# A change to a kernel

A Trainium2 kernel in Tile. Each change is traced through the code before it is run; then its result is given, and at the end why.

## The inputs

From the reference program:

~~~python
D_MODEL = 2048
BATCH = 1
SEQ = 1024
DEPTH = 1
GRID_W = 64
CTX_LEN = 256
N_MIXERS = 2
N_HEADS = 16
HEAD_DIM = D_MODEL // N_HEADS
NA_MAX_ROWS = 8
NA_COLS = 16
CONV_WIDTH = 3
N_EXPERTS = 16
EC_FACTOR = 2
D_FF_EXPERT = D_MODEL // 2
N_MOD = 6
RMS_EPS = 1e-6
NEG_INF = -1e30
N_CONV_LAYERS = (DEPTH + N_MIXERS - 1) // N_MIXERS
N_NA_LAYERS = DEPTH // N_MIXERS
kernel_name = "hybrid_shortconv_natten_ecmoe_dit"
_drawn_inputs = setup_inputs
def setup_inputs(seed: int = 0) -> dict:
    key = jax.random.key(seed)
    ks = jax.random.split(key, 20)
    D, F, E = D_MODEL, D_FF_EXPERT, N_EXPERTS
    nrm = jax.random.normal
    return {
        'x': nrm(ks[0], (BATCH, SEQ, D), jnp.float32),
        'c': nrm(ks[1], (BATCH, D), jnp.float32),
        'ctx': nrm(ks[2], (BATCH, CTX_LEN, D), jnp.float32),
        'c_ctx': nrm(ks[3], (D,), jnp.float32),
        'w_ada': nrm(ks[4], (DEPTH, D, N_MOD * D), jnp.float32) * (0.5 * D ** -0.5),
        'b_ada': nrm(ks[5], (DEPTH, N_MOD * D), jnp.float32) * 0.01,
        'norm_g': 1.0 + 0.02 * nrm(ks[6], (DEPTH, 2, D), jnp.float32),
        'conv_w_in': nrm(ks[7], (N_CONV_LAYERS, D, 3 * D), jnp.float32) * D ** -0.5,
        'conv_w': nrm(ks[8], (N_CONV_LAYERS, CONV_WIDTH, D), jnp.float32) * CONV_WIDTH ** -0.5,
        'conv_w_out': nrm(ks[9], (N_CONV_LAYERS, D, D), jnp.float32) * D ** -0.5,
        'attn_w_qkv': nrm(ks[10], (N_NA_LAYERS, D, 3 * D), jnp.float32) * D ** -0.5,
        'attn_w_out': nrm(ks[11], (N_NA_LAYERS, D, D), jnp.float32) * D ** -0.5,
        'attn_rpb': 0.1 * nrm(ks[12], (N_NA_LAYERS, N_HEADS, 2 * NA_MAX_ROWS - 1, 2 * NA_COLS - 1), jnp.float32),
        'w_router': nrm(ks[13], (DEPTH, D, E), jnp.float32) * D ** -0.5,
        'w1': nrm(ks[14], (DEPTH, E, D, F), jnp.float32) * D ** -0.5,
        'w3': nrm(ks[15], (DEPTH, E, D, F), jnp.float32) * D ** -0.5,
        'w2': nrm(ks[16], (DEPTH, E, F, D), jnp.float32) * F ** -0.5,
        'final_g': 1.0 + 0.02 * nrm(ks[17], (D,), jnp.float32),
    }
def setup_inputs(seed=0):
    import zlib
    import numpy as np
    out = dict(_drawn_inputs(seed))
    spreads = {}
    factors = {'b_ada': 3.645, 'norm_g': 3.933, 'final_g': 2.823}
    for name, (base, spread) in spreads.items():
        noise = np.random.default_rng([zlib.crc32(name.encode()), seed]).standard_normal(out[name].shape)
        drawn = base * np.exp(spread * noise) if base else spread * noise
        out[name] = __import__('jax').numpy.asarray(drawn.astype(out[name].dtype))
    for name, factor in factors.items():
        out[name] = (out[name] * factor).astype(out[name].dtype)
    return out
~~~

## The kernel

This version passes the check below. Parts that the changes do not touch are left out, as marked.

~~~python
from contextlib import ExitStack
import concourse.bass as bass
import concourse.tile as tile
from concourse import mybir
from concourse._compat import with_exitstack
F32 = mybir.dt.float32
F32R = mybir.dt.float32r
BF16 = mybir.dt.bfloat16
I32 = mybir.dt.int32
AF = mybir.ActivationFunctionType
OP = mybir.AluOpType
AX = mybir.AxisListType
P = 128
N = 1024
D = 2048
E = 16
F = 1024
CAP = 128
NC_ = N // P
# ... lines 20 to 27 stand in the diff
def hybrid_layer(ctx: ExitStack, tc: tile.TileContext, x, c, w_ada, b_ada, norm_g, w_in, w_conv, w_out,
                 w_router, w1, w3, w2, final_g, out):
    nc = tc.nc
# ... lines 31 to 46 stand in the diff
        return psum.tile([P, 512], F32, name="tr", tag="tr", bufs=2)
    mm = nc.tensor.matmul
    def v3(t, b=128):
        return t.rearrange("p (a b) -> p a b", b=b)
    def split(raw, hi=None, lo=None):
        hi = part("hi") if hi is None else hi
        lo = part("lo") if lo is None else lo
        nc.scalar.copy(hi, raw)
        nc.vector.tensor_sub(lo, raw, hi.bitcast(F32))
        return hi, lo
# ... lines 57 to 62 left out
    before = consts.tile([P, P], BF16, name="before")
    nc.vector.tensor_scalar(before, iot, 0.0, None, op0=OP.is_gt)
    ones_b = consts.tile([P, P], BF16, name="ones_b")
    nc.vector.memset(ones_b, 1.0)
    ones = consts.tile([P, 1], F32, name="ones")
    nc.vector.memset(ones, 1.0)
    ones_row = consts.tile([1, P], F32, name="ones_row")
    nc.vector.memset(ones_row, 1.0)
    mhalf = consts.tile([P, 1], F32, name="mhalf")
    nc.vector.memset(mhalf, -0.5)
    slot_ids = iot
# ... lines 74 to 80 stand in the diff
    nc.scalar.dma_start(rows[96:128], dram(b_ada, 0, [P, 32], [1, P]))
    wr = consts.tile([P, KD, E], F32, name="wr")
    nc.scalar.dma_start(wr, dram(w_router, 0, [E, P], [P * E, KD], [1, E]))
    cols = consts.tile([P, P], F32, name="cols")
    silu_c = consts.tile([P, KD], F32, name="silu_c")
    ng1, ng2 = cols[:, 16:32], cols[:, 32:48]
    ba1 = cols[:, 96:112]
# ... lines 88 to 94 stand in the diff
        ps = tr_bank()
        nc.tensor.transpose(ps[:, :P], rows, ident)
        nc.vector.tensor_copy(cols, ps[:, :P])
        nc.scalar.activation(silu_c, cols[:, 0:16], AF.Silu)
        nc.vector.tensor_scalar(cols[:, 112:128], cols[:, 112:128], 1.0, None, op0=OP.add)
        ps = tr_bank()
        nc.tensor.transpose(ps[:, :16], rows2, ident[:16, :16])
        nc.vector.tensor_copy(fgc, ps[:, :16])
    g2c = consts.tile([P, KD], F32, name="g2c")
    def spread(dst, col, b):
        ps = tr_bank()
        for i in range(4):
            nc.tensor.transpose(ps[:, i * P:(i + 1) * P], col[:, 4 * b + i:4 * b + i + 1].to_broadcast([P, P]), ident)
        nc.scalar.copy(dst, ps)
    G1 = consts.tile([P, KD], F32, name="G1")
# ... lines 110 to 209 stand in the diff
        nc.vector.tensor_scalar(v, v, 1.0 / D, EPS, op0=OP.mult, op1=OP.add)
        rsqrt(ss[:, c_, 3:4], v)
    def x_scale(c_):
# ... lines 213 to 229 stand in the diff
    columns()
    x_scale(0)
    for c_ in range(NC_):
        if c_ + 2 < NC_:
            x_stats(c_ + 2)
# ... lines 235 to 352 stand in the diff
    wo_n = [0, 0]
    def wo_load():
        i = wo_n[0]
# ... lines 356 to 362 stand in the diff
    def wo_split():
        i = wo_n[1]
        if i >= len(wo_seq):
            return
        wo[wo_seq[i]] = split(wraw.pop(i))
# ... lines 368 to 370 left out
    def z_load(pt, i):
        c0, n = PARTS[pt]
        t = slot(name="zraw")[:, :zk(pt) * n * P]
        nc.sync.dma_start(v3(t, n * P), zd[i * zk(pt):(i + 1) * zk(pt), :, c0 * P:(c0 + n) * P]
                          .rearrange("k p t -> p k t"))
        zraw[pt, i] = t
    def z_split(pt, i):
        raw = zraw.pop((pt, i))
        w = zk(pt) * PARTS[pt][1] * P
        if pt == 0 and i == 0:
            hi, lo = own("xg", F32R, "hi"), own("xg", F32R, "lo")
        else:
            hi, lo = slot(F32R, "hi"), slot(F32R, "lo")
        zhl[pt, i] = split(raw, hi[:, :w], lo[:, :w])
    def x_load(pt, q):
        c0, n = PARTS[pt]
        xq_t[pt, q] = []
        for i in range(0, n, 2):
            m = min(2, n - i)
            t = slot(name="xq")[:, :m * 512]
            nc.sync.dma_start(v3(t, 512), dram(x, (c0 + i) * P * D + q * 512, [D, P], [P * D, m], [1, 512]))
            xq_t[pt, q].append(t)
    pre = []
    for kp in range(7):
        pre.append((lambda kp=kp: z_load(0, kp)))
        if kp:
            pre.append((lambda kp=kp: z_split(0, kp - 1)))
        if kp in (1, 2, 3, 4):
            pre.append(wo_load)
        if kp in (4, 5):
# ... lines 401 to 439 stand in the diff
    rbias_row = consts.tile([1, E], F32, name="rbias_row")
    ps = tr_bank()
    for k in range(KD):
        mm(ps[:1, :E], S2[:, k:k + 1], wr[:, k], start=k == 0, stop=k == KD - 1)
    nc.vector.tensor_copy(rbias_row, ps[:1, :E])
    def spread_bias():
        ps = tr_bank()
        mm(ps[:, :E], ones_row, rbias_row, start=True, stop=True)
        nc.vector.tensor_copy(rbias, ps[:, :E])
    g1b = [own("y", name="g1b") for _ in range(2)]
    for i in range(2):
        nc.gpsimd.dma_start(g1b[i], mods[:, i * 1024:(i + 1) * 1024].to_broadcast([P, 1024]))
    x1d = [scratch.tile([N, 1024], F32, name=f"x1d{i}") for i in range(2)]
    accd = [scratch.tile([N, 1024], F32, name=f"accd{i}") for i in range(2)]
    def out_mm(bank, pt, i, q, k):
        kz, n = zk(pt), PARTS[pt][1]
        zh, zl = zhl[pt, k // kz]
        wh, wl = wo[pt, q, k // 2]
        zs = slice((k % kz) * n * P + i * P, (k % kz) * n * P + (i + 1) * P)
        ws = slice((k % 2) * 512, (k % 2 + 1) * 512)
        mm(bank, zh[:, zs], wh[:, ws], start=k == 0, stop=False)
        mm(bank, zh[:, zs], wl[:, ws], start=False, stop=False)
        mm(bank, zl[:, zs], wh[:, ws], start=False, stop=k == KD - 1)
    ss2 = consts.tile([P, NC_, 4], F32, name="ss2")
    r2 = consts.tile([P, NC_], F32, name="r2")
    aff = consts.tile([P, NC_, E], F32, name="aff")
# ... lines 466 to 468 left out
    def part_of(ch):
        pt = 0 if ch < 3 else 1 if ch < 6 else 2
        return pt, ch - PARTS[pt][0]
    def xblock(ch, q):
# ... lines 473 to 484 stand in the diff
        for dst in (x1d, accd):
            for i in range(0, n, 2):
                m = min(2, n - i)
                r0 = (c0 + i) * P
                nc.gpsimd.dma_start(dst[q // 2][r0:r0 + m * P, (q % 2) * 512:(q % 2 + 1) * 512]
                                    .rearrange("(c p) d -> p c d", p=P),
                                    v3(xq_t[pt, q][i // 2], 512))
    def out_transpose(ch, q):
        xq = xblock(ch, q)
# ... lines 494 to 500 stand in the diff
        pt, i0 = part_of(ch)
        if pt not in lbank:
            lbank[pt] = acc_bank()
        for i in range(4):
            k = 4 * q + i
            mm(lbank[pt][:, i0 * E:(i0 + 1) * E], xT[:, i * P:(i + 1) * P], wrp[:, k],
               start=i0 == 0 and k == 0, stop=k == KD - 1, skip_group_check=True)
    log_todo = []
    def router_step():
        if log_todo:
            out_logits(*log_todo.pop(0))
        if todo:
            t = todo.pop(0)
# ... lines 514 to 557 left out
        while key not in wo:
# ... lines 559 to 562 left out
    def out_part(pt, hooks):
        c0, n = PARTS[pt]
        kz = zk(pt)
        for q in range(4):
# ... lines 567 to 570 left out
            bk = [acc_bank() for _ in range(n)]
# ... lines 572 to 621 left out
    def down_chunks(e):
        for hf in range(2):
            for k in range(KF):
                chunks.append((w2, e * F * D + k * P * D + hf * 1024, D, False))
# ... lines 626 to 632 left out
    down_chunks(E - 1)
    def is_nat(i):
        return chunks[i][3]
# ... lines 636 to 647 stand in the diff
    def c_split():
        i = nsplit[0]
        if i >= len(chunks):
            return
        if not is_nat(i):
            chl[i] = split(craw.pop(i))
        nsplit[0] += 1
    rows_e, rank_ps, rank_n = {}, {}, {}
    def rank_rows(e, c0, c1):
        if c0 == 0:
            rows_e[e] = slot(name="arow")
        for b in range(c0 // 4, (c1 + 3) // 4):
            lo, hi = max(c0, 4 * b), min(c1, 4 * b + 4)
            ps = tr_bank()
            for ch in range(lo, hi):
                nc.tensor.transpose(ps[:, (ch - 4 * b) * P:(ch - 4 * b + 1) * P],
                                    aff[:, ch, e:e + 1].to_broadcast([P, P]), ident)
            nc.scalar.copy(rows_e[e][:, lo * P:hi * P], ps[:, (lo - 4 * b) * P:(hi - 4 * b) * P])
    def rank_part(e, src, t0, t1):
        if e not in rank_ps:
            rank_ps[e] = acc_bank()
# ... lines 669 to 675 stand in the diff
        if t1 > m:
            nc.vector.tensor_scalar(g[:, m * P:t1 * P], row[:, m * P:t1 * P], a, None, op0=OP.is_le)
        own = t0 <= src < t1
        if own:
            nc.vector.scalar_tensor_tensor(g[:, N:N + P], row[:, src * P:(src + 1) * P], a, before,
                                           op0=OP.is_equal, op1=OP.mult)
        todo_mm = [(t, g[:, t * P:(t + 1) * P]) for t in range(t0, t1)]
        if own:
            todo_mm.append((src, g[:, N:N + P]))
        def count():
            for t, w in todo_mm:
                mm(ps[:, t:t + 1], w, ones_b[:, :1], start=rank_n[e] == 0, stop=True, skip_group_check=True)
                rank_n[e] += 1
        rank_todo.append(count)
    rank_todo = []
# ... lines 691 to 704 stand in the diff
    for i, f in enumerate(top_rounds(0)):
        hooks.setdefault((1 + i // 8, 2 * (i % 8)), []).append(f)
    out_part(1, hooks)
    hooks = {(0, 1): [lambda: rms2(1)], (0, 12): [lambda: softmax(1)], (1, 0): [lambda: rank_rows(0, 0, 6)]}
    for c_ in range(6):
        hooks.setdefault((1, 2 * c_ + 2), []).append(lambda c_=c_: rank_part(0, c_, 0, 6))
        hooks.setdefault((1, 2 * c_ + 4), []).insert(0, rank_flush)
    for i, f in enumerate(top_rounds(1)):
        hooks.setdefault((2 + i // 9, 1 + i % 9), []).append(f)
    for q in range(4):
        for k in range(1, 16, 2):
            hooks.setdefault((q, k), []).append(lambda q=q, k=k: prefetch(1 if k % 4 == 3 else q // 3,
                                                                         K1 + max(0, 2 * (4 * q + k // 4 - 12))))
    aux = consts.tile([P, NC_, E, 6], F32R, name="aux")
# ... lines 719 to 740 left out
        ps = tr_bank()
# ... lines 742 to 746 left out
    def place_2():
        pt = tr_bank()
# ... lines 749 to 753 left out
        for m in range(2):
            mm(pf4[:, m], before, ge[:, m], start=True, stop=False)
            for t in range(1, NC_):
                mm(pf4[:, m, t:], ones_b, ge[:, m, :NC_ - t], start=False, stop=t == NC_ - 1)
        nb = need[:, None, :].to_broadcast([P, NC_, E])
# ... lines 759 to 763 left out
        nc.vector.scalar_tensor_tensor(pos_all, pos_all, 1.0, sel, op0=OP.add, op1=OP.mult)
        nc.vector.tensor_scalar(pos_all, pos_all, -1.0, None, op0=OP.add)
    info, xg, oh_t = {}, {}, {}
    def select(e):
        if e == 0:
# ... lines 769 to 775 stand in the diff
            nc.vector.tensor_tensor(v3(oh)[:, 4 * b:4 * b + 4], slot_ids[:, None, :].to_broadcast([P, 4, P]),
                                    pos[:, 4 * b:4 * b + 4, None].to_broadcast([P, 4, P]), op=OP.is_equal)
            for k in range(4 * b, 4 * b + 4):
                mm(ps[:, :6], oh[:, k * P:(k + 1) * P], aux[:, k, e], start=k == 0, stop=k == NC_ - 1)
        inf = mp.tile([P, 4], F32, name="inf", bufs=4)
        idx = mp.tile([P, 1], I32, name="idx", bufs=4)
# ... lines 782 to 785 left out
    def half_rows(name):
        return own(name)
    def gather(e):
        idx = info[e][1]
        xg[e] = [half_rows("xg") for _ in range(2)]
        for hf in range(2):
# ... lines 792 to 800 left out
    def xe_part(e, b, quick=False):
# ... lines 802 to 805 left out
        t, hi, lo = xe[e][b // 2]
        g = xg[e][b // 2]
        ps = tr_bank()
# ... lines 809 to 824 left out
        for i in range(4):
            k = 4 * b + i
            s = slice((k % 8) * P, (k % 8 + 1) * P)
            nc.scalar.activation(t[:, s], ps[:, i * P:(i + 1) * P], AF.Identity, bias=S2[:, k:k + 1],
                                 scale=G2[:, k:k + 1])
        s = slice((b % 2) * 512, (b % 2 + 1) * 512)
        split(t[:, s], hi[:, s], lo[:, s])
    def use_chunk(i, banks, sf, sh, sl, first, last):
        if is_nat(i):
            w = craw.pop(i)
            for b in range(2):
                mm(banks[b], sf, w[:, b * 512:(b + 1) * 512], start=first, stop=last)
            return
        wh, wl = chl.pop(i)
        for w, a, f, l in ((wh, sh, first, False), (wl, sh, False, False), (wh, sl, False, last)):
            for b in range(2):
# ... lines 841 to 847 stand in the diff
            nc.vector.tensor_mul(hm[:, s], ub[b], hm[:, s])
        hmid[e] = hm
    def hid_part(e, b):
        if b == 0:
            hT2[e] = (slot(F32R, "hh"), slot(F32R, "hl"))
        hh, hl = hT2[e]
        hm = hmid[e]
        ps = tr_bank()
        for i in range(4):
            nc.tensor.transpose(ps[:, i * P:(i + 1) * P], hm[:, (4 * b + i) * P:(4 * b + i + 1) * P], ident)
        s = slice(b * 512, (b + 1) * 512)
        nc.scalar.copy(hh[:, s], ps)
# ... lines 860 to 866 stand in the diff
        while nsplit[0] <= min(i + SL, len(chunks) - 1):
            c_split()
        for _ in range(2):
            if nload[0] - i < kcap(i):
                c_load()
        return i
    def seg_up(e, hooks):
        ab = [acc_bank() for _ in range(2)]
        ub = [acc_bank() for _ in range(2)]
        for k in range(KD):
            t, xh, xl = xe[e][k // 8]
            s = slice((k % 8) * P, (k % 8 + 1) * P)
            for bk in (ab, ub):
# ... lines 880 to 884 left out
    def seg_down(e, hooks, emit):
        hh, hl = hT2[e]
        for hf in range(2):
# ... lines 888 to 895 left out
    def y_evac(e, hf, yb):
        y = half_rows("y")
        for b in range(2):
            s = slice(b * 512, (b + 1) * 512)
            nc.vector.scalar_tensor_tensor(y[:, s], yb[b], info[e][0][:, 2:3], g2b[hf][:, s], op0=OP.mult, op1=OP.mult)
        return y
    def down_scatter(e, hooks):
        def emit(hf, yb):
            y = y_evac(e, hf, yb)
            nc.gpsimd.indirect_dma_start(out=accd[hf][:, :],
                                         out_offset=bass.IndirectOffsetOnAxis(ap=info[e][1][:, :1], axis=0),
                                         in_=y, in_offset=None, compute_op=OP.add)
        seg_down(e, hooks, emit)
    rank_rows(0, 6, 8)
    for c_ in (6, 7, 0, 1, 2, 3, 4, 5):
        rank_part(0, c_, 0 if c_ > 5 else 6, 8)
# ... lines 912 to 918 stand in the diff
        c_split()
# ... lines 920 to 926 stand in the diff
        h = {k: [] for k in range(KD)}
        if e < E:
            h[8].append(lambda: select(e))
# ... lines 930 to 933 left out
    h = {k: [] for k in range(KD)}
# ... lines 935 to 937 left out
    for i, f in enumerate(rounds):
# ... lines 939 to 941 left out
    h[11] += [lambda: select(1), lambda: gather(1)]
    h[15] += [lambda: gathered(1, 0), lambda: gathered(1, 1)]
    seg_up(0, h)
# ... lines 945 to 951 stand in the diff
    for e in range(E - 2):
        h = {k: [] for k in range(16)}
        h[3].append(lambda: gathered(e + 2, 0))
# ... lines 955 to 959 left out
    L = E - 1
    oht = slot(F32R, "oht")
    h = {k: [] for k in range(16)}
    h[3].append(lambda: hid_part(L, 0))
    h[4].append(lambda: hid_part(L, 1))
    def oht_part(b):
        ps = tr_bank()
# ... lines 967 to 977 left out
        for hf in range(2):
# ... lines 979 to 989 left out
    def combine_0(ch):
        bk = [acc_bank() for _ in range(2)]
# ... lines 992 to 996 left out
        sq = slot(name="sq")
        nc.scalar.activation(sq, t, AF.Square, accum_out=sf[:, ch, 0:1])
    def combine_1(ch):
        bk = [acc_bank() for _ in range(2)]
# ... lines 1001 to 1003 left out
        sq = slot(name="sq")
# ... lines 1005 to 1012 left out
    def finish_0(ch):
        r, bk = sf[:, ch, 4:5], mid.pop(ch)
# ... lines 1015 to 1069 left out
        args.append(nc.dram_tensor(name, a.shape, mybir.dt.from_np(a.dtype), kind="ExternalInput").ap())
# ... lines 1071 to 1075 left out
~~~

## The check

Each version is built for the chip and then run in the instruction-level simulator with its race detector on. The run must end, and the outputs must be finite and agree with the reference within bounds. A version can fail by a data race, a semaphore race, a deadlock, NaN or inf, wrong values, a read of memory that it has not written, or a refusal by the build. The simulator fills memory that was never written with NaN and refuses most reads of bytes that still belong to an earlier tile. Tile gives a tile its slot at its first write; tiles of one tag take their slots in the order in which the code first writes them, while other ready work may be reordered; a deadlock over slots is found when the kernel is built.

## Change 1, to the kernel above

~~~diff
--- before.py
+++ after.py
@@ -20,8 +20,8 @@
 KD = D // P
 KF = F // P
 EPS = 1e-6
-NSLOT = 32
-NPART = 10
+TAGS = {"s": 28, "p": 9, "w": 4, "c": 4, "a": 3}
+NQ = 4
 def dram(t, offset, *dims):
     return bass.AP(tensor=t.tensor, offset=t.offset + offset, ap=[list(d) for d in dims])
 @with_exitstack
@@ -31,16 +31,16 @@
     x = x.rearrange("b n d -> (b n) d")
     out = out.rearrange("b n d -> (b n) d")
     consts = ctx.enter_context(tc.tile_pool(name="consts", bufs=1))
-    slots = ctx.enter_context(tc.tile_pool(name="slots", bufs=NSLOT))
+    slots = ctx.enter_context(tc.tile_pool(name="slots", bufs=4))
     scratch = ctx.enter_context(tc.tile_pool(name="scratch", bufs=1, space=bass.MemoryType.DRAM))
     psum = ctx.enter_context(tc.tile_pool(name="psum", bufs=2, space=bass.MemoryType.PSUM))
     ctx.enter_context(tc.manual_schedule())
-    def slot(dtype=F32, name="s"):
-        return slots.tile([P, 1024], dtype, name=name, tag="s")
+    def slot(dtype=F32, name="s", tag="s"):
+        return slots.tile([P, 1024], dtype, name=name, tag=tag, bufs=TAGS[tag])
     def own(tag, dtype=F32, name=None):
-        return slots.tile([P, 1024], dtype, name=name or tag, tag=tag, bufs=2)
+        return slot(dtype, name or tag, {"y": "c", "xg": "w"}[tag])
     def part(name):
-        return slots.tile([P, 1024], F32R, name=name, tag="p", bufs=NPART)
+        return slot(F32R, name, "p")
     def acc_bank():
         return psum.tile([P, 512], F32, name="acc", tag="acc", bufs=6)
     def tr_bank():
@@ -74,7 +74,7 @@
     nc.gpsimd.iota(slot_ids, pattern=[[1, P]], base=0, channel_multiplier=0, allow_small_or_imprecise_dtypes=True)
     work = ctx.enter_context(ExitStack())
     wp = work.enter_context(tc.tile_pool(name="work", bufs=2))
-    rows = slot(name="rows")[:, :P]
+    rows = slot(name="rows", tag="w")[:, :P]
     nc.scalar.dma_start(rows[0:16], dram(c, 0, [P, 16], [1, P]))
     nc.scalar.dma_start(rows[16:48], dram(norm_g, 0, [P, 32], [1, P]))
     nc.scalar.dma_start(rows[48:96], dram(w_conv, 0, [P, 48], [1, P]))
@@ -88,7 +88,7 @@
     ba2 = cols[:, 112:128]
     def wc(i, j):
         return cols[:, 48 + 16 * i + j:49 + 16 * i + j]
-    rows2 = slot(name="rows2")[:16, :P]
+    rows2 = slot(name="rows2", tag="w")[:16, :P]
     nc.scalar.dma_start(rows2, dram(final_g, 0, [P, 16], [1, P]))
     fgc = consts.tile([P, KD], F32, name="fgc")
     def columns():
@@ -110,100 +110,101 @@
     S1 = consts.tile([P, KD], F32, name="S1")
     G2 = consts.tile([P, KD], F32, name="G2")
     S2 = consts.tile([P, KD], F32, name="S2")
-    ada1_acc, ada1_ps, ada1_raw, ada1_n = {}, {}, {}, [0]
-    def load_ada1(upto):
-        while ada1_n[0] < min(upto, 64):
-            i = ada1_n[0]
-            g, r = divmod(i, 8)
-            t = slot(name="wa")
+    wa_raw = {}
+    def wa_load(i, tag):
+        g, r = divmod(i, 8)
+        t = slot(name="wa", tag=tag)
+        if g < 8:
             for a in range(2):
                 nc.sync.dma_start(t[:, a * 512:(a + 1) * 512].rearrange("p (m b) -> p m b", m=2),
                                   dram(w_ada, (2 * r + a) * P * 6 * D + g * 256, [6 * D, P], [D, 2], [1, 256]))
-            ada1_raw[i] = t
-            ada1_n[0] += 1
-    def load_win(h):
-        n, half = divmod(h, 2)
-        j, part = divmod(n, 3)
-        col = (2, 1, 0)[part] * D + j * P
-        t = slot(name="wraw")
-        nc.sync.dma_start(v3(t), dram(w_in, half * 8 * P * 3 * D + col, [3 * D, P], [P * 3 * D, 8], [1, P]))
-        return t
-    xrow = []
-    for c_ in range(NC_):
-        xrow.append([slots.tile([P, 1024], F32, name="xrow", tag="p", bufs=NPART) if c_ < 5 else slot(name="xrow")
-                     for _ in range(2)])
-        for hf in range(2):
-            nc.sync.dma_start(xrow[c_][hf], x[c_ * P:(c_ + 1) * P, hf * 1024:(hf + 1) * 1024])
-    load_ada1(8)
-    raws, whl = {}, {}
-    hhi, hlo = [None] * KD, [None] * KD
-    def win_split(h):
-        whl[h] = split(raws.pop(h))
-    def conv_in_mm(banks, h, k8, first, last):
-        whi, wlo = whl[h]
-        k = (h % 2) * 8 + k8
-        ws, wl = whi[:, k8 * P:(k8 + 1) * P], wlo[:, k8 * P:(k8 + 1) * P]
-        for i, (w, hh) in enumerate(((ws, hhi[k]), (ws, hlo[k]), (wl, hhi[k]))):
-            for b in range(2):
-                mm(banks[b], w, hh[:, b * 512:(b + 1) * 512], start=first and i == 0, stop=last and i == 2)
-    banks = {}
-    def conv_k(k, n):
-        if n not in banks:
-            banks[n] = [acc_bank(), acc_bank()]
-        conv_in_mm(banks[n], 2 * n + k // 8, k % 8, k == 0, k == KD - 1)
-        if k % 8 == 7:
-            whl.pop(2 * n + k // 8)
-    def ada1_step(i):
+        else:
+            m, q = divmod(g, 4)
+            col = m * D + q * 512
+            if r == 0:
+                a = wp.tile([P, 512], F32, name="ada_acc") if g < 20 else slot(name="ada_acc", tag="w")[:, :512]
+                nc.gpsimd.memset(a, 0.0)
+                nc.gpsimd.dma_start(a[0:1], dram(b_ada, col, [512, 1], [1, 512]))
+                wa_acc[g] = a
+            nc.sync.dma_start(v3(t, 512), dram(w_ada, r * 2 * P * 6 * D + col, [6 * D, P], [P * 6 * D, 2], [1, 512]))
+        wa_raw[i] = t
+    wa_acc, wa_ps = {}, {}
+    def wa_step(i, on_pe=()):
         g, r = divmod(i, 8)
-        if r == 0:
-            ada1_acc[g] = wp.tile([P, 512], F32, name="ada_acc")
-            ada1_ps[g] = tr_bank()
-        acc, ps = ada1_acc[g], ada1_ps[g]
-        t = ada1_raw.pop(i).rearrange("p (a m) -> p a m", a=2)
-        on_pe = r in ADA_PE
-        for a in range(2 - on_pe):
+        if r == 0 and g < 8:
+            wa_acc[g] = wp.tile([P, 512], F32, name="ada_acc")
+            if on_pe:
+                wa_ps[g] = tr_bank()
+        acc = wa_acc[g]
+        t = v3(wa_raw.pop(i), 512)
+        for a in range(2):
             k = 2 * r + a
-            if k == 0:
+            if k in on_pe:
+                for b in range(4):
+                    mm(wa_ps[g][:, b:b + 1], t[:, a, b * P:(b + 1) * P], silu_c[:, k:k + 1],
+                       start=k == on_pe[0] and b == 0, stop=False, skip_group_check=True)
+            elif k == 0 and g < 8:
                 nc.vector.tensor_scalar(acc, t[:, a], silu_c[:, k:k + 1], None, op0=OP.mult)
             else:
                 nc.vector.scalar_tensor_tensor(acc, t[:, a], silu_c[:, k:k + 1], acc, op0=OP.mult, op1=OP.add)
-        if on_pe:
-            k = 2 * r + 1
-            for b in range(4):
-                mm(ps[:, b:b + 1], t[:, 1, b * P:(b + 1) * P], silu_c[:, k:k + 1],
-                   start=r == ADA_PE[0] and b == 0, stop=False, skip_group_check=True)
-        load_ada1(i + 1 + LA1)
-    ADA_PE = (1, 3, 5, 7)
-    LA1 = 9
-    def ada1_sum(g):
-        acc, ps = ada1_acc.pop(g), ada1_ps[g]
+    mods = scratch.tile([1, D], F32, name="mods")
+    def wa_sum(g):
+        acc = wa_acc.pop(g)
+        m, q = divmod(g, 4)
+        if m == 2:
+            ps = tr_bank()
+            mm(ps[0:1], ones, acc, start=True, stop=True)
+            row = acc[0:1]
+            nc.scalar.copy(row, ps[0:1])
+            nc.gpsimd.dma_start(mods[:, q * 512:(q + 1) * 512], row)
+            return
+        first = g not in wa_ps
+        ps = wa_ps.pop(g, None)
+        if first:
+            ps = tr_bank()
         for b in range(4):
-            mm(ps[:, b:b + 1], acc[:, b * P:(b + 1) * P], ones, start=False, stop=True, skip_group_check=True)
-    def ada1_finish(g):
-        ps = ada1_ps.pop(g)
-        d2 = slice(2 * g, 2 * g + 2)
-        nc.vector.tensor_add(S1[:, d2], ps[:, 0:2], ba1[:, d2])
-        nc.vector.tensor_add(G1[:, d2], ps[:, 2:4], ba2[:, d2])
-        nc.vector.tensor_mul(G1[:, d2], G1[:, d2], ng1[:, d2])
-    hT_todo = {}
-    def hT(j):
-        th = slot(name="hT")
-        if j < 2:
-            hi, lo = part("hi"), part("lo")
-        elif j < 4:
-            hi, lo = own("y", F32R, "hi"), own("xg", F32R, "lo")
+            mm(ps[:, b:b + 1], acc[:, b * P:(b + 1) * P], ones, start=first and b == 0, stop=True,
+               skip_group_check=True)
+        if g < 8:
+            d2 = slice(2 * g, 2 * g + 2)
+            nc.vector.tensor_add(S1[:, d2], ps[:, 0:2], ba1[:, d2])
+            nc.vector.tensor_add(G1[:, d2], ps[:, 2:4], ba2[:, d2])
+            nc.vector.tensor_mul(G1[:, d2], G1[:, d2], ng1[:, d2])
+            return
+        s = slice(4 * q, 4 * q + 4)
+        if m == 4:
+            nc.vector.scalar_tensor_tensor(G2[:, s], ps[:, :4], 1.0, ng2[:, s], op0=OP.add, op1=OP.mult)
         else:
-            hi, lo = slot(F32R, "hi"), slot(F32R, "lo")
-        nc.scalar.activation(hi, xT[j], AF.Identity, bias=S1[:, j:j + 1], scale=G1[:, j:j + 1])
-        nc.scalar.activation(th, xT[j], AF.Identity, bias=S1[:, j:j + 1], scale=G1[:, j:j + 1])
-        hhi[j], hlo[j] = hi, lo
-        eng = nc.gpsimd if j % 2 and j < KD - 2 else nc.vector
-        hT_todo[j] = lambda: eng.tensor_tensor(lo, th, hi.bitcast(F32), op=OP.subtract)
+            nc.vector.tensor_copy((S2 if m == 3 else g2c)[:, s], ps[:, :4])
+    wa_n = [32, 32]
+    def wa_ahead(n, upto):
+        while wa_n[0] < min(wa_n[1] + n, upto):
+            wa_load(wa_n[0], "a" if wa_n[0] < 160 else "s")
+            wa_n[0] += 1
+    def wa_next(upto, ahead):
+        i = wa_n[1]
+        if i >= upto:
+            return
+        wa_ahead(1, upto)
+        wa_step(i)
+        wa_n[1] += 1
+        if i % 8 == 7:
+            wa_sum(i // 8)
+        wa_ahead(ahead, upto)
+    xrow = []
+    for c_ in range(NC_):
+        xrow.append([slot(name="xrow") for _ in range(2)])
+        for hf in range(2):
+            nc.sync.dma_start(xrow[c_][hf], x[c_ * P:(c_ + 1) * P, hf * 1024:(hf + 1) * 1024])
+    LA1 = 8
+    for i in range(LA1):
+        wa_load(i, "s")
     ss = consts.tile([P, NC_, 4], F32, name="ss")
-    xT = [slot(name="xT") for _ in range(KD)]
+    xT = {}
+    xs = scratch.tile([8, P, N], F32, name="xs")
     def x_stats(c_):
         for hf in range(2):
-            sq = slot(name="sq")
+            sq = slot(name="sq", tag="w")
             nc.scalar.activation(sq, xrow[c_][hf], AF.Square, accum_out=ss[:, c_, hf:hf + 1])
         v = ss[:, c_, 2:3]
         nc.vector.tensor_add(v, ss[:, c_, 0:1], ss[:, c_, 1:2])
@@ -213,17 +214,21 @@
         for hf in range(2):
             nc.vector.tensor_scalar(xrow[c_][hf], xrow[c_][hf], ss[:, c_, 3:4], None, op0=OP.mult)
     def x_transpose(c_):
-        s = slice(c_ * P, (c_ + 1) * P)
         for q in range(4):
             ps = acc_bank()
             for i in range(4):
                 k = (4 * q + i) % 8
                 nc.tensor.transpose(ps[:, i * P:(i + 1) * P], xrow[c_][q // 2][:, k * P:(k + 1) * P], ident)
-            for i in range(4):
-                if q < 2 - c_ % 2:
-                    nc.scalar.copy(xT[4 * q + i][:, s], ps[:, i * P:(i + 1) * P])
-                else:
-                    nc.vector.tensor_copy(xT[4 * q + i][:, s], ps[:, i * P:(i + 1) * P])
+            if c_ % 2 == 0:
+                xT[q, c_ // 2] = slot(name="xT", tag="c" if q == 0 else "p" if q > 1 or c_ == 6 else "a")
+            t = v3(xT[q, c_ // 2], 256)[:, :, (c_ % 2) * P:(c_ % 2 + 1) * P]
+            if q == 1 or (q == 3 and c_ % 2):
+                nc.scalar.copy(t, v3(ps))
+            else:
+                nc.vector.tensor_copy(t, v3(ps))
+            if c_ % 2 and q > 1:
+                nc.gpsimd.dma_start(xs[4 * q - 8:4 * q - 4, :, (c_ - 1) * P:(c_ + 1) * P].rearrange("k p t -> p k t"),
+                                    v3(xT.pop((q, c_ // 2)), 256))
         xrow[c_] = None
     x_stats(0)
     x_stats(1)
@@ -235,118 +240,271 @@
         if c_ + 1 < NC_:
             x_scale(c_ + 1)
         x_transpose(c_)
-    def win_load3(half):
-        for n in range(3):
-            raws[2 * n + half] = load_win(2 * n + half)
-    win_load3(0)
-    for g in range(10):
-        for r in range(8):
-            if g < 8:
-                ada1_step(8 * g + r)
-            if r == 1 and 0 < g < 9:
-                ada1_sum(g - 1)
-                ada1_finish(g - 1)
-                for j in (2 * g - 2, 2 * g - 1):
-                    hT(j)
-            if r in (3, 4) and 0 < g < 9:
-                hT_todo.pop(2 * g - 5 + r)()
-            if g == 1 and 2 <= r < 5:
-                win_split(2 * r - 4)
-            if g == 4 and r == 7:
-                win_load3(1)
-            if 2 <= g and 1 <= r < 4:
-                k = 2 * (g - 2) + 1
-                conv_k(k, r - 1)
-            if g == 5 and 4 <= r < 7:
-                win_split(2 * r - 7)
-            if 0 < g < 9 and 5 <= r:
-                conv_k(2 * (g - 1), r - 5)
-        if g == 8:
-            for h in range(6, 9):
-                raws[h] = load_win(h)
-    mods = scratch.tile([1, D], F32, name="mods")
-    ada_units = [(m, q) for m in (2, 3, 4, 5) for q in range(4)]
-    ada_loads = [(u, kk) for u in range(len(ada_units)) for kk in range(8)]
-    ada_raw, ada_acc = {}, {}
-    def ada_load(i):
-        if i >= len(ada_loads):
+    S = {}
+    def cols_of(j):
+        return S1[:, j:j + 1], G1[:, j:j + 1]
+    def h_start(j):
+        out_ = []
+        for k in (2 * j, 2 * j + 1):
+            b, g = cols_of(k)
+            t = slot(name="hT", tag="s" if j < 2 else "c")
+            for i in range(4):
+                nc.scalar.activation(t[:, i * 256:(i + 1) * 256], v3(xT[k // 4, i], 256)[:, k % 4], AF.Identity,
+                                     bias=b, scale=g)
+            out_.append(t)
+        if j % 2:
+            for i in range(4):
+                xT.pop((j // 2, i))
+        return out_
+    def h_load(j):
+        out_ = []
+        for k in (2 * j, 2 * j + 1):
+            t = slot(name="hT", tag="c" if j % 2 else "a")
+            nc.sync.dma_start(t, xs[k - 8])
+            out_.append(t)
+        return out_
+    def h_again(j, tt):
+        for k, t in zip((2 * j, 2 * j + 1), tt):
+            b, g = cols_of(k)
+            nc.scalar.activation(t, t, AF.Identity, bias=b, scale=g)
+        return tt
+    def s_steps(j, tt, tag):
+        ev, od = tt
+        q = j % NQ
+        L, H = slice(0, 512), slice(512, 1024)
+        raw, tl = {}, {}
+        def two(name):
+            tl[name] = slot(F32R, "sh"), slot(F32R, "sl")
+            return tl[name]
+        def a11():
+            t = slot(F32R, "sa")
+            nc.scalar.copy(t[:, L], ev[:, L])
+            nc.vector.tensor_sub(t[:, H], ev[:, L], t[:, L].bitcast(F32))
+            S[1, q] = t[:, L], t[:, H]
+        def half(name, src, i, keys):
+            if i == 0:
+                two(name)
+            hi, lo = tl[name]
+            s = H if i else L
+            nc.scalar.copy(hi[:, s], src[:, s])
+            nc.vector.tensor_sub(lo[:, s], src[:, s], hi[:, s].bitcast(F32))
+            S[keys[i], q] = hi[:, s], lo[:, s]
+        def s12(i):
+            if i == 0:
+                raw[0] = slot(name="sr", tag=tag)
+                nc.vector.tensor_add(raw[0][:, L], ev[:, H], od[:, H])
+            else:
+                nc.vector.tensor_sub(raw[0][:, H], raw[0][:, L], ev[:, L])
+            half("12", raw[0], i, (5, 6))
+        def s34(i):
+            if i == 0:
+                raw[1] = slot(name="sr", tag=tag)
+                nc.vector.tensor_sub(raw[1][:, L], ev[:, L], ev[:, H])
+            else:
+                nc.vector.tensor_sub(raw[1][:, H], od[:, L], raw[0][:, H])
+            half("34", raw[1], i, (7, 3))
+        return [a11, lambda: s12(0), lambda: s12(1), lambda: half("o", od, 0, (2, 4)), lambda: s34(0),
+                lambda: s34(1), lambda: half("o", od, 1, (2, 4))]
+    ORDER = (1, 5, 6, 2, 7, 3, 4)
+    NU = 24
+    units = [(ph, jp, pt) for ph in range(2) for jp in range(8) for pt in range(3)]
+    wraw, parts = {}, {}
+    def w_load(u):
+        if u >= len(units):
             return
-        u, kk = ada_loads[i]
-        m, q = ada_units[u]
-        col = m * D + q * 512
-        if kk == 0:
-            a = wp.tile([P, 512], F32, name="ada_acc")
-            nc.gpsimd.memset(a, 0.0)
-            nc.gpsimd.dma_start(a[0:1], dram(b_ada, col, [512, 1], [1, 512]))
-            ada_acc[u] = a
-        t = slot(name="ada_raw").rearrange("p (a b) -> p a b", b=512)
-        nc.sync.dma_start(t, dram(w_ada, kk * 2 * P * 6 * D + col, [6 * D, P], [P * 6 * D, 2], [1, 512]))
-        ada_raw[i] = t
-    def ada_use(i):
-        if i < 0 or i >= len(ada_loads):
+        ph, jp, pt = units[u]
+        col = (2, 1, 0)[pt] * D + jp * 256
+        wraw[u] = []
+        for kh in range(2):
+            t = slot(name="wraw", tag="w")
+            nc.sync.dma_start(v3(t, 256), dram(w_in, (8 * ph + kh) * P * 3 * D + col,
+                                               [3 * D, P], [2 * P * 3 * D, NQ], [1, 256]))
+            wraw[u].append(t)
+    tsum = {}
+    def produce(u, s):
+        if u >= len(units):
             return
-        u, kk = ada_loads[i]
-        m, q = ada_units[u]
-        t, a = ada_raw.pop(i), ada_acc[u]
-        for r in range(2):
-            k = 2 * kk + r
-            nc.vector.scalar_tensor_tensor(a, t[:, r], silu_c[:, k:k + 1], a, op0=OP.mult, op1=OP.add)
-        if kk == 7:
-            sum_todo.append((u, a))
-    sum_todo = []
-    def ada_sum():
-        if not sum_todo:
-            return
-        u, a = sum_todo.pop()
-        m, q = ada_units[u]
-        ps = tr_bank()
-        if m == 2:
-            mm(ps[0:1], ones, a, start=True, stop=True)
-            row = a[0:1]
-            nc.scalar.copy(row, ps[0:1])
-            nc.gpsimd.dma_start(mods[:, q * 512:(q + 1) * 512], row)
+        w0, w1 = (t.rearrange("p (q n c) -> p q n c", q=NQ, n=2) for t in wraw[u])
+        b11, b12, b21, b22 = w0[:, :, 0], w0[:, :, 1], w1[:, :, 0], w1[:, :, 1]
+        p = ORDER[s]
+        if p in (5, 7):
+            t = slot(name="tsum", tag="p")
+            if p == 5:
+                tsum[u] = t
+            else:
+                tsum[u, 1] = t
+            src = v3(t[:, :512])
+            nc.vector.tensor_sub(src, b12 if p == 5 else b22, b11 if p == 5 else b12)
+        elif p == 6:
+            src = v3(tsum[u][:, 512:])
+            nc.vector.tensor_sub(src, b22, v3(tsum[u][:, :512]))
+        elif p == 4:
+            src = v3(tsum.pop((u, 1))[:, 512:])
+            nc.vector.tensor_sub(src, b21, v3(tsum.pop(u)[:, 512:]))
         else:
-            for i in range(4):
-                mm(ps[:, i:i + 1], a[:, i * P:(i + 1) * P], ones, start=True, stop=True)
-            s = slice(4 * q, 4 * q + 4)
-            if m in (3, 5):
-                nc.vector.tensor_copy((S2 if m == 3 else g2c)[:, s], ps[:, :4])
-            else:
-                nc.vector.scalar_tensor_tensor(G2[:, s], ps[:, :4], 1.0, ng2[:, s], op0=OP.add, op1=OP.mult)
+            src = {1: b11, 2: b21, 3: b22}[p]
+        t = part("wp")
+        hi, lo = t[:, :512], t[:, 512:]
+        nc.scalar.copy(v3(hi), src)
+        nc.vector.tensor_sub(v3(lo), src, v3(hi).bitcast(F32))
+        parts[u, p] = hi, lo
+        if s == 6:
+            wraw.pop(u)
+    def product(u, p, bank, qs, start):
+        wh, wl = parts[u, p]
+        for q in qs:
+            sh, sl = S[p, q]
+            c = slice(q * P, (q + 1) * P)
+            for i, (w, a) in enumerate(((wh, sh), (wh, sl), (wl, sh))):
+                mm(bank, w[:, c], a, start=start and q == qs[0] and i == 0, stop=q == qs[-1] and i == 2,
+                   skip_group_check=True)
+        if qs[-1] == NQ - 1:
+            parts.pop((u, p))
+    part_sums = scratch.tile([NU, 2, P, N], F32, name="psums")
     zd = scratch.tile([KD, P, N], F32, name="zd")
     conv = {}
-    def evac(n):
-        j, part = divmod(n, 3)
-        bk = banks.pop(n)
-        if part == 0:
-            u = slot(name="u")
-            for b in range(2):
-                nc.scalar.copy(u[:, b * 512:(b + 1) * 512], bk[b])
-            conv[j] = u
-        elif part == 1:
-            u = conv[j]
-            for b in range(2):
-                s = slice(b * 512, (b + 1) * 512)
-                nc.vector.tensor_mul(u[:, s], bk[b], u[:, s])
-            t = slot(name="cv")
-            nc.vector.tensor_scalar(t, u, wc(1, j), None, op0=OP.mult)
-            nc.vector.scalar_tensor_tensor(t[:, 1:], u[:, :N - 1], wc(0, j), t[:, 1:], op0=OP.mult, op1=OP.add)
-            nc.vector.scalar_tensor_tensor(t[:, :N - 1], u[:, 1:], wc(2, j), t[:, :N - 1], op0=OP.mult, op1=OP.add)
-            conv[j] = t
-        else:
-            t = conv.pop(j)
-            for b in range(2):
-                s = slice(b * 512, (b + 1) * 512)
-                nc.vector.tensor_mul(t[:, s], bk[b], t[:, s])
-            nc.gpsimd.dma_start(zd[j], t)
-    NH = 96
-    LA = 4
-    for h in range(9, 6 + LA):
-        raws[h] = load_win(h)
-    for h in (6, 7):
-        whl[h] = split(raws.pop(h), slot(F32R, "hi"), slot(F32R, "lo"))
-    for n in range(3):
-        evac(n)
+    def out_tiles(u):
+        tag = "a" if units[u][0] and units[u][2] == 2 else "c"
+        return slot(name="c1", tag=tag), slot(name="c2", tag=tag)
+    def unit_done(u, c1, c2):
+        ph, jp, pt = units[u]
+        if ph == 0:
+            for i, t in enumerate((c1, c2)):
+                nc.gpsimd.dma_start(part_sums[u, i], t)
+            return
+        for i, t in enumerate((c1, c2)):
+            nc.gpsimd.dma_start(t, part_sums[u - NU, i], accum_op=OP.add)
+        conv[pt] = c1, c2
+        if pt == 1:
+            late.extend([lambda: gate(jp), lambda: taps(jp, 0), lambda: taps(jp, 1)])
+        elif pt == 2:
+            late.append(lambda: emit(jp))
+    late = []
+    def gate(jp):
+        for i in range(2):
+            u, c = conv[0][i], conv[1][i]
+            nc.vector.tensor_mul(u, c, u)
+            nc.scalar.activation(c, u, AF.Copy, scale=wc(1, 2 * jp + i))
+    def taps(jp, i):
+        u, t, j = conv[0][i], conv[1][i], 2 * jp + i
+        nc.vector.scalar_tensor_tensor(t[:, 1:], u[:, :N - 1], wc(0, j), t[:, 1:], op0=OP.mult, op1=OP.add)
+        nc.vector.scalar_tensor_tensor(t[:, :N - 1], u[:, 1:], wc(2, j), t[:, :N - 1], op0=OP.mult, op1=OP.add)
+    def emit(jp):
+        for i in range(2):
+            t, b = conv[1][i], conv[2][i]
+            nc.vector.tensor_mul(t, b, t)
+            nc.gpsimd.dma_start(zd[2 * jp + i], t)
+    def steady(u, hooks):
+        c1, c2 = None, None
+        banks = {}
+        for s, p in enumerate(ORDER):
+            b = {1: "y", 5: "z", 6: "y", 2: "x", 7: "y", 3: "z", 4: "y"}[p]
+            if p in (1, 5, 2):
+                banks[b] = acc_bank()
+            bk = banks[b]
+            product(u, p, bk, range(NQ), p in (1, 5, 2))
+            if p == 1:
+                c1, c2 = out_tiles(u)
+            L, H = slice(0, 512), slice(512, 1024)
+            if p in (1, 5, 6, 4):
+                dst = {1: c1[:, L], 5: c2[:, H], 6: c2[:, L], 4: c1[:, H]}[p]
+                nc.scalar.copy(dst, bk)
+            else:
+                dst = {2: c1[:, L], 7: c2[:, H], 3: c2[:, L]}[p]
+                nc.vector.tensor_add(dst, bk, dst)
+            produce(u + 1, s)
+            if s == 6 and u + 3 != NU + 1:
+                w_load(u + 3)
+            for f in hooks.get(s, ()):
+                f()
+        unit_done(u, c1, c2)
+    wide_bank = {}
+    def wide_pair(u, q, prods=ORDER):
+        for p in prods:
+            if q == 0:
+                wide_bank[p] = tr_bank() if p == ORDER[-1] else acc_bank()
+            product(u, p, wide_bank[p], (q,), q == 0)
+    def wide_done(u):
+        L, H = slice(0, 512), slice(512, 1024)
+        c1, c2 = out_tiles(u)
+        bk = wide_bank
+        nc.scalar.copy(c1[:, L], bk[1])
+        nc.vector.tensor_add(c2[:, L], bk[6], c1[:, L])
+        nc.vector.tensor_add(c1[:, H], bk[7], c2[:, L])
+        nc.vector.tensor_add(c1[:, L], bk[2], c1[:, L])
+        nc.vector.tensor_add(c2[:, H], bk[5], c1[:, H])
+        nc.vector.tensor_add(c2[:, L], bk[5], c2[:, L])
+        nc.vector.tensor_add(c2[:, L], bk[3], c2[:, L])
+        nc.vector.tensor_add(c1[:, H], bk[4], c1[:, H])
+        bk.clear()
+        unit_done(u, c1, c2)
+    ON_PE = (1, 3, 5, 7, 9, 11, 12, 13, 14, 15)
+    todo_s = []
+    for g in range(5):
+        if g:
+            wa_sum(g - 1)
+            todo_s = s_steps(g - 1, h_start(g - 1), "s" if g < 3 else "c")
+        for r in range(8):
+            if g < 4:
+                wa_step(8 * g + r, ON_PE)
+                if 8 * g + r + LA1 < 32:
+                    wa_load(8 * g + r + LA1, "s")
+            if g == 0 and r == 4:
+                w_load(0)
+            if g == 1 and r == 4:
+                w_load(1)
+            if g == 1 and r > 0:
+                produce(0, r - 1)
+            if r > 1 - (g == 4) and todo_s:
+                todo_s.pop(0)()
+        while todo_s:
+            todo_s.pop(0)()
+        if g:
+            wide_pair(0, g - 1)
+    wa_ahead(2, 112)
+    wide_done(0)
+    for s in range(7):
+        produce(1, s)
+    w_load(2)
+    w_load(3)
+    goal = [32.0]
+    def background(rate, upto, ahead):
+        goal[0] = min(goal[0] + rate, upto)
+        while wa_n[1] < int(goal[0] + 1e-6):
+            wa_next(upto, ahead)
+    def run_late():
+        if late:
+            late.pop(0)()
+    def hooks_of(rate, upto, ahead):
+        h = {s: [lambda: background(rate, upto, ahead)] for s in range(7)}
+        for s in (3, 4, 5):
+            h[s].append(run_late)
+        return h
+    for u in range(1, NU - 1):
+        steady(u, hooks_of(80 / 150, 112, 2))
+    tt = [h_load(4), h_load(5)]
+    todo_s = []
+    for q in range(4):
+        wide_pair(NU - 1, q)
+        if q == 3:
+            wide_done(NU - 1)
+            for s in range(7):
+                produce(NU, s)
+        for f in s_steps(4 + q, h_again(4 + q, tt.pop(0)), "w"):
+            f()
+        if q < 2:
+            tt.append(h_load(6 + q))
+    w_load(NU + 1)
+    wa_ahead(1, 160)
+    for q in range(4):
+        wide_pair(NU, q)
+    wide_done(NU)
+    for s in range(7):
+        produce(NU + 1, s)
+    w_load(NU + 2)
+    w_load(NU + 3)
+    for u in range(NU + 1, 2 * NU - 1):
+        steady(u, hooks_of(48 / 146, 160, 1))
     PARTS = ((0, 3), (3, 3), (6, 2))
     wo_seq = [(pt, q, kp) for pt in range(3) for q in range(4) for kp in range(8)]
     wraw, wo, zraw, zhl, xq_t = {}, {}, {}, {}, {}
@@ -356,7 +514,7 @@
         if i >= len(wo_seq):
             return
         pt, q, kp = wo_seq[i]
-        t = slot(name="woraw")
+        t = slot(name="woraw", tag="s" if i < 4 else "a")
         nc.sync.dma_start(v3(t, 512), dram(w_out, 2 * kp * P * D + q * 512, [D, P], [P * D, 2], [1, 512]))
         wraw[i] = t
         wo_n[0] += 1
@@ -401,39 +559,22 @@
             pre.append(wo_split)
     pre.append(lambda: z_split(0, 6))
     pre.append(lambda: x_load(0, 0))
-    LAST = NH - 2
-    na = 0
-    for i in range(2):
-        ada_load(na + i)
-    for h in range(6, NH):
-        n, half = divmod(h, 2)
-        if h + LA < NH:
-            raws[h + LA] = load_win(h + LA)
-        for _ in range(2):
-            ada_load(na + 2)
-            ada_use(na)
-            na += 1
-        if h + 2 < NH:
-            win_split(h + 2)
-        if half == 0:
-            banks[n] = [acc_bank(), acc_bank()]
-        for k8 in range(8):
-            conv_in_mm(banks[n], h, k8, half == 0 and k8 == 0, half == 1 and k8 == 7)
-            if h >= LAST:
-                for _ in range(2):
-                    if pre:
-                        pre.pop(0)()
-        whl.pop(h)
-        ada_sum()
-        if half:
-            evac(n)
+    def pre_hook(n):
+        for _ in range(n):
+            if pre:
+                pre.pop(0)()
+    h = hooks_of(1, 160, 1)
+    for s in range(1, 7):
+        h[s].append(lambda s=s: pre_hook(4 if s > 2 else 2))
+    steady(2 * NU - 1, h)
+    while late:
+        late.pop(0)()
     while pre:
         pre.pop(0)()
     z_load(0, 7)
     work.close()
     mp = ctx.enter_context(tc.tile_pool(name="moe", bufs=2))
     p2 = ctx.enter_context(ExitStack())
-    big = p2.enter_context(tc.tile_pool(name="big", bufs=2))
     wrp = consts.tile([P, KD, E], F32, name="wrp")
     nc.vector.tensor_tensor(wrp, wr, G2[:, :, None].to_broadcast([P, KD, E]), op=OP.mult)
     rbias = consts.tile([P, E], F32, name="rbias")
@@ -473,12 +614,12 @@
         pt, i = part_of(ch)
         return xq_t[pt, q][i // 2][:, (i % 2) * 512:(i % 2 + 1) * 512]
     def out_evac(bank, ch, q):
-        t = big.tile([P, 512], F32, name="tmp")
+        t = slot(name="tmp", tag="c")[:, :512]
         nc.vector.tensor_mul(t, bank, g1b[q // 2][:, (q % 2) * 512:(q % 2 + 1) * 512])
         xq = xblock(ch, q)
         nc.vector.tensor_add(xq, t, xq)
     def out_square(ch, q):
-        t = big.tile([P, 512], F32, name="tmp")
+        t = slot(name="tmp", tag="c")[:, :512]
         nc.scalar.activation(t, xblock(ch, q), AF.Square, accum_out=ss2[:, ch, q:q + 1])
     def x1_store(pt, q):
         c0, n = PARTS[pt]
@@ -494,7 +635,7 @@
         ps = tr_bank()
         for i in range(4):
             nc.tensor.transpose(ps[:, i * P:(i + 1) * P], xq[:, i * P:(i + 1) * P], ident)
-        xT = big.tile([P, 512], F32, name="x1T")
+        xT = slot(name="x1T", tag="w")[:, :512]
         nc.scalar.copy(xT, ps)
         return xT
     def out_logits(ch, q, xT):
@@ -636,12 +777,12 @@
     craw, chl = {}, {}
     nload = [0]
     nsplit = [0]
-    def c_load(pool=None):
+    def c_load(tag="s"):
         i = nload[0]
         if i >= len(chunks):
             return
         src, off, stride, _ = chunks[i]
-        t = pool.tile([P, 1024], F32, name="craw", tag="e") if pool else slot(name="craw")
+        t = slot(name="craw", tag=tag)
         nc.sync.dma_start(t, dram(src, off, [stride, P], [1, 1024]))
         craw[i] = t
         nload[0] += 1
@@ -669,7 +810,7 @@
             rank_n[e] = 0
         ps, row = rank_ps[e], rows_e[e]
         a = aff[:, src, e:e + 1]
-        g = slots.tile([P, 2048], BF16, name="cmp", tag="s")
+        g = slots.tile([P, 2048], BF16, name="cmp", tag="s", bufs=TAGS["s"])
         m = min(max(src + 1, t0), t1)
         if m > t0:
             nc.vector.tensor_scalar(g[:, t0 * P:m * P], row[:, t0 * P:m * P], a, None, op0=OP.is_lt)
@@ -691,14 +832,18 @@
     def rank_flush():
         while rank_todo:
             rank_todo.pop(0)()
-    K0, K1, K, SL = 5, 22, 24, 3
+    K0, K1, K, SL = 5, 18, 22, 3
     K2, NR0 = 8, 3
     KG, KH = 12, 13
     def prefetch(n, limit):
         for _ in range(n):
             if nload[0] < limit:
                 c_load()
-    out_part(0, {(0, 5): [spread_bias]})
+    hooks = {(0, 5): [spread_bias]}
+    for q in range(4):
+        for k in range(1, 16, 2):
+            hooks.setdefault((q, k), []).append(lambda: wa_next(192, 2))
+    out_part(0, hooks)
     hooks = {(0, 1): [lambda: rms2(0)], (0, 12): [lambda: softmax(0)]}
     for q in range(3):
         hooks.setdefault((q, 13), []).append(lambda: prefetch(2, K0))
@@ -769,7 +914,7 @@
             pos = rank_ps.pop(e)[:, :NC_]
         else:
             pos = pos_all[:, :, e]
-        oh = slot(F32R, "oh")
+        oh = slot(F32R, "oh", "w")
         oh_t[e] = oh
         ps = tr_bank()
         for b in range(2):
@@ -841,7 +986,7 @@
                 mm(banks[b], a, w[:, b * 512:(b + 1) * 512], start=f, stop=l)
     hmid, hT2 = {}, {}
     def gate_up(e, ab, ub):
-        hm = slot(name="hm")
+        hm = slot(name="hm", tag="w")
         for b in range(2):
             s = slice(b * 512, (b + 1) * 512)
             nc.scalar.activation(hm[:, s], ab[b], AF.Silu)
@@ -860,7 +1005,7 @@
         nc.vector.tensor_sub(hl[:, s], ps, hh[:, s].bitcast(F32))
     step = [0]
     def kcap(i):
-        return 30 if i < 32 else 28 if i < 64 else K
+        return 26 if i < 32 else 24 if i < 64 else K
     def next_chunk():
         i = step[0]
         step[0] += 1
@@ -912,7 +1057,6 @@
         rank_flush()
     select(0)
     p2.close()
-    fin = ctx.enter_context(tc.tile_pool(name="fin", bufs=2))
     gather(0)
     rounds = top_rounds(2)
     for _ in range(SL):
@@ -920,7 +1064,7 @@
     for _ in range(NR0):
         rounds.pop(0)()
     for _ in range(2):
-        c_load(fin)
+        c_load("a")
     gathered(0, 0)
     xe_part(0, 0, True)
     def up_hooks(e):
@@ -945,7 +1089,7 @@
     for b in range(4):
         xe_part(1, b)
     h = up_hooks(2)
-    g2b = [fin.tile([P, 1024], F32, name="g2b", tag="e") for _ in range(2)]
+    g2b = [slot(name="g2b", tag="a") for _ in range(2)]
     for b in range(4):
         h[8 + b].append(lambda b=b: spread(g2b[b // 2][:, (b % 2) * 512:(b % 2 + 1) * 512], g2c, b))
     seg_up(1, h)
~~~

### Trace

1. The diff, in order.
   - Slots become tags: s 28, p 9, w 4, c 4, a 3. `own("y")` goes to c and `own("xg")` to w.
   - `rows`, `rows2` and `sq` move to w.
   - The ada passes merge into `wa_load`/`wa_step`/`wa_sum`.
   - x^T is kept for 8 blocks and spilled to `xs` for the other 8.
   - The w_in product becomes a seven-product scheme (`s_steps`, `produce`, `product`, `steady`, `wide_*`) in two K phases, with sums parked in `part_sums`.
   - `pre` runs inside the last unit.
   - `tmp`, `x1T`, `oh`, `hm`, `craw` and `g2b` move to tags. K1, K, `kcap` and the `wa_next` hooks change.

2. Algebra. With A11=ev[L], A12=od[L], A21=ev[H], A22=od[H], `s12` gives S1=A21+A22 (key 5) and S2=S1-A11 (key 6). `s34` gives S3=A11-A21 (key 7) and S4=A12-S2 (key 3). `half("o"...)` gives keys 2 and 4. `produce` gives T1=b12-b11, T2=b22-T1, T3=b22-b12, and b21-T2 for p=4.
   In `steady`, bank y holds P1, then P1+P6=U2, then U2+P7=U3, then U3+P4. Bank z holds P5, then P5+P3.
   Thus c1[L]=P1+P2, c2[H]=U3+P5, c2[L]=U2+P5+P3 and c1[H]=U3+P4, with P4 already negated. Those are C11, C22, C12 and C21. `wide_done` reaches the same four sums.

3. Is accumulation across reads sound? p 6, 7, 3, 4 start False in a bank whose first product had start at q=0, i=0. The Trainium skill's PSUM page says a matmul without `first_mm` adds where the bit is set, that engine reads leave the bits alone, and that a synchronised read of a partial sum is allowed. Each product covers the full [128,512], so no stale column remains.

4. Weight indices. `w_load` takes row block 8ph+kh+2q and 256 columns at jp*256. n=0 belongs to j=2jp and n=1 to 2jp+1, matching `emit` and `wc(., 2*jp+i)`. Phase 1 reads `part_sums[u - NU]`, written by the same (jp, pt). The accumulating DMA is issued from gpsimd, which the Trainium skill's DMA page requires; its destination is fully written by the evacuations first.

5. PSUM count. `wide_pair` holds six acc banks plus one of two tr banks. At g=2 and g=3 `wa_ps` needs the other tr bank. `wa_sum(g-1)` finishes the old one before `wa_step(8*g)` writes the new one, so two suffice. No `wa_sum` occurs during units 23 and 24, since background runs only from `steady`.

6. Tag s, early. 16 xrow + 8 wa = 24. At g=2: 7 S tiles, up to 8 wa, 2 hT, 2 sr and 7 more S make 26. At g=3 there are 14 S and 8 wa, and the seven new S tiles begin at r=2 when 5 wa remain: below 28. At g=4: 21+7 = 28 exactly, with hT and sr in c and no wa in s. For phase 1, `wide_pair(23, q)` is the last reader of S[.,q] before `s_steps(4+q)` writes seven replacements.

7. Tag p. At g=1 one xT tile (q=1, c_=6) is held. Before p=4's part there are 6 parts, xT, `tsum[u]` and `tsum[u,1]` = 9. The subtract that forms p=4's source is `tsum[u]`'s last reader and precedes the part's copy, so the part fits.
   In `steady` the counts after each step are 7, 8, 8, 8, 9, 9, 8: never above 9.

8. Tag w. `w_load(2)` and `w_load(3)` follow units 0 and 1. In `steady`, `w_load(u+3)` follows `produce(u+1, 6)`, so there are 2 units = 4 tiles. At u=22 the load of 25 is skipped. That leaves unit 24's two tiles plus two `sr` tiles from `s_steps(..., "w")` = 4. `w_load(25)` comes after `produce(24)` and before `produce(25)`, so the tiles exist when read.

9. Tags c and a. xT q=0 takes 4 c; j=2 starts after `h_start(1)` has read them, then 2 hT + 2 sr = 4. Before unit 23 finishes, h7's two tiles plus two outputs = 4.
   In phase 1 conv[0] and conv[1] fill c. Gate and taps run in the pt=2 unit and free conv[0]; the next pt=0 unit takes those two, and `emit` at its s=3 frees conv[1]. The pt=2 outputs sit in a: 2 + 1 wa = 3.
   `emit` reads conv[1] before the next pt=1 unit replaces it.

10. ada progress. 154 calls × 80/150 passes 80, so wa_n reaches 112; 154 × 48/146 passes 48, reaching 160. `h_again` needs g up to 7 (64). `wrp` and `rbias_row` need G2 and S2, complete at 160. The 32 hooks in `out_part(0)` finish 192, before `spread` reads g2c.
   For g<4 `on_pe` starts the bank at k=1, b=0, and k=0 initialises `acc`. For later groups `first` sets start, except for m == 2, where the call has `start=True`.

11. `pre` inside unit 47: do its s tiles fit while S tiles live? S frees 4 after p=1, 8 more after p=6, 8 after p=3. Hooks: s=1 takes z0, z1 (2 of 4). By the end of s=4 the peak is three woraw, two zraw and six split tiles = 11 of 12. At s=5 there are 20. The first split pair goes to w, empty by then. z6 reads zd 12 and 13, emitted in unit 45; z7 is loaded after `late` drains.

12. `out_part(0)`: w holds the zhl pair. `wa_ahead(2)` allocates the next `ada_acc` at local step 6 while the old one lives until step 7, giving four tiles between k=13 and k=15. Could an `x1T` be first written and then needed there? The calls of `router_step` are in left-out lines, so this stays open. Similarly p drops from 10 to 9 for wo pairs; the printed `pre` splits two, so four pairs would still fit. woraw from i=4 has three slots; the steady lookahead is unprinted.

13. Later tags. xg 2 + oh + hm = 4 w. c holds g1b 2 + tmp 2, later the y tiles. The two `craw` tiles in a are early chunks, consumed in `seg_up(0)` before g2b is written.

14. Space. Slots grow from 46 to 48 tiles (184 to 192 KiB); `big` (2 tags × 2 × 2 KiB) and `fin` (2 × 4 KiB) go, 8 KiB at each point. So the later peak is unchanged. The work phase is 192 + 4 KiB plus consts; the full const total is not printed, but the listed items come to about 9 KiB of the remaining 12.

15. Weighing. Algebra, indices and every printable slot count close, several exactly at their limit. Rounding grows mildly with the sums, while the hi/lo three-product form is kept. The riskiest new access is the S replacement at 28 of 28, closed by `wide_pair(NU - 1, q)` standing before `s_steps(4 + q, ...)`. The remaining doubt is a slot cycle in w during `out_part(0)`, which no printed line establishes. The forecast is a pass.

Verdict before the run: it passes the check (chance of passing: 69 in 100).

### Result

The version passed the check. It also gave the right result on a Trainium2 chip.

## Why change 1 passed

A near version deadlocked:

~~~text
DeadlockException: Deadlock detected!
Tile woraw_7982 (needed by I-7983, InstDMACopy from kernel.py::518) is waiting for a slot of tag 'a' of pool 'slots' (bufs=3); all of that tag's slots are held by c1_7918, c2_7919, woraw_7956.
If the tiles on a line above must be live at the same time, raise bufs= for their tag or give some of them another tag.
  line 1216, in kernel: with tile.TileContext(nc) as tc:
~~~

From that version to this one:

~~~diff
--- before.py
+++ after.py
@@ -515,5 +515,5 @@
             return
         pt, q, kp = wo_seq[i]
-        t = slot(name="woraw", tag="a")
+        t = slot(name="woraw", tag="s" if i < 4 else "a")
         nc.sync.dma_start(v3(t, 512), dram(w_out, 2 * kp * P * D + q * 512, [D, P], [P * D, 2], [1, 512]))
         wraw[i] = t
~~~

The place most easily broken is tag "a", three slots, in the last unit, `steady(2 * NU - 1, h)`. That unit has ph 1 and pt 2, so `out_tiles` puts c1 and c2 in "a". Their last reader is `emit`, which `unit_done` appends to `late` at the unit's end and which runs in the `while late` loop after `steady` returns. Inside that unit `pre_hook` issues four `wo_load` calls (kp 1 to 4), and the first `wo_split` stands after the fourth.

The near version wrote `tag="a"` for every woraw: two outputs plus four raw tiles wanted three slots, and every release came later in the code. Its message says this: woraw_7982 waits while c1_7918, c2_7919 and woraw_7956 hold "a". These are likely the last unit's outputs and the first and second woraw tiles; the message does not name the unit.

`tag="s" if i < 4 else "a"` moves exactly those four loads to "s", where S tiles are already being released: 4 after p=1, 12 after p=6, 20 after p=3. Demand there comes nearest its limit during s=4, at 11 of 12; it rises further from s=5 on, but 20 slots are free by then.

The rule comes from the message and the code: a tag's slots must be released by work that does not itself lie behind the waiting tile. The chip result is a separate observation.

The trace in hindsight. The forecast was right. Step 11 decided it: it counts the woraw tiles in "s" and finds 11 of 12, which holds on recount. Step 9 gave "a" as full with two outputs and one wa, but neither step joined this to woraw, and step 15 named another place as the riskiest.

Step 7 is false at its end: "7, 8, 8, 8, 9, 9, 8". After the last step only the seven parts of the next unit remain, both tsum tiles having been popped, so the last number is 7; the bound of 9 stands.

The result settles step 12's doubt: no slot cycle arises in w or in the later woraw loads. Step 12 rested on left-out lines, and step 14's const total was only partly printed.

To carry over. When a prefetch is moved into the last unit of a loop and shares a tag with that unit's outputs, count the slots between the first prefetched tile and the line that reads the outputs last.
